# A change to a kernel

A Trainium2 kernel in Tile for eight cores. Each change is traced through the code before it is run; then its result is given, and at the end why.

## The inputs

From the reference program:

~~~python
D_MODEL = 1024
BATCH = 1
SEQ = 1024
DEPTH = 1
HEAD_DIM = 64
POOL_WINDOWS = (2, 4, 8, 16)
POOL_GROUP_DIM = D_MODEL // 16
POOL_DIM = len(POOL_WINDOWS) * POOL_GROUP_DIM
ATTN_GROUPS = ((128, 1), (512, 4), (2048, 16))
N_ATTN_HEADS = (D_MODEL - POOL_DIM) // HEAD_DIM
HEADS_PER_GROUP = N_ATTN_HEADS // len(ATTN_GROUPS)
ATTN_DIM = N_ATTN_HEADS * HEAD_DIM
D_MIX = POOL_DIM + ATTN_DIM
D_IN = POOL_DIM + 3 * ATTN_DIM
D_FF = 64 * int(math.ceil(8 * D_MODEL / (3 * 64)))
RMS_EPS = 1e-6
kernel_name = "hymba_pool_dilated_alibi_macaron"
_drawn_inputs = setup_float32
def setup_float32(seed: int = 0) -> dict:
    key = jax.random.key(0)
    ks = jax.random.split(key, 20)
    f32 = jnp.float32
    def nrm(k, shape, fan_in):
        return jax.random.normal(k, shape, f32) * (fan_in ** -0.5)
    def gain(k, n):
        return 1.0 + 0.02 * jax.random.normal(k, (DEPTH, n), f32)
    return {
        "x": jax.random.normal(ks[0], (BATCH, SEQ, D_MODEL), f32),
        "g_ffn1_pre": gain(ks[1], D_MODEL),
        "w1_gate": nrm(ks[2], (DEPTH, D_MODEL, D_FF), D_MODEL),
        "w1_up": nrm(ks[3], (DEPTH, D_MODEL, D_FF), D_MODEL),
        "w1_down": nrm(ks[4], (DEPTH, D_FF, D_MODEL), D_FF),
        "g_ffn1_post": gain(ks[5], D_MODEL),
        "g_mix_pre": gain(ks[6], D_MODEL),
        "w_in": nrm(ks[7], (DEPTH, D_MODEL, D_IN), D_MODEL),
        "w_pool_lin": nrm(ks[8], (DEPTH, len(POOL_WINDOWS), POOL_GROUP_DIM, POOL_GROUP_DIM), POOL_GROUP_DIM),
        "pool_scale": gain(ks[9], POOL_DIM),
        "w_out": nrm(ks[10], (DEPTH, D_MIX, D_MODEL), D_MIX),
        "g_mix_post": gain(ks[11], D_MODEL),
        "g_ffn2_pre": gain(ks[12], D_MODEL),
        "w2_gate": nrm(ks[13], (DEPTH, D_MODEL, D_FF), D_MODEL),
        "w2_up": nrm(ks[14], (DEPTH, D_MODEL, D_FF), D_MODEL),
        "w2_down": nrm(ks[15], (DEPTH, D_FF, D_MODEL), D_FF),
        "g_ffn2_post": gain(ks[16], D_MODEL),
    }
def setup_float32(seed=0):
    import zlib
    import numpy as np
    out = dict(_drawn_inputs(seed))
    spreads = {}
    factors = {'g_ffn1_pre': 3.802,
     'g_ffn1_post': 5.631,
     'g_mix_pre': 3.698,
     'pool_scale': 12.003,
     'g_mix_post': 11.96,
     'g_ffn2_pre': 20.5,
     'g_ffn2_post': 36.563}
    for name, (base, spread) in spreads.items():
        noise = np.random.default_rng([zlib.crc32(name.encode()), seed]).standard_normal(out[name].shape)
        drawn = base * np.exp(spread * noise) if base else spread * noise
        out[name] = __import__('jax').numpy.asarray(drawn.astype(out[name].dtype))
    for name, factor in factors.items():
        out[name] = (out[name] * factor).astype(out[name].dtype)
    return out
def setup_inputs():
    return {k: jnp.asarray(v).astype(jnp.bfloat16) for k, v in setup_float32(0).items()}
~~~

## The kernel

This version passes the check below.

~~~python
import numpy as np
import ml_dtypes
from concourse import mybir
import concourse.bass as bass
from concourse.replica_groups import get_cc_xor_peer_info, get_hbm_peer
BF = mybir.dt.bfloat16
F32 = mybir.dt.float32
ALU = mybir.AluOpType
ACT = mybir.ActivationFunctionType
GROUPS = [list(range(8))]
FF = 1376
PIECES = [(0, 256), (256, 640), (640, 1024), (1024, 1376)]
FCH = [(i * 128, min(FF, i * 128 + 128)) for i in range(11)]
NEG = -1e30
WARM0 = 14
FZ = 304
def input_shard_spec():
    return {
        "x": (None, ("core_a", "core_b"), None),
        "w1_gate": (None, None, "hbm"),
        "w1_up": (None, None, "hbm"),
        "w1_down": (None, "hbm", None),
        "w2_gate": (None, None, "hbm"),
        "w2_up": (None, None, "hbm"),
        "w2_down": (None, "hbm", None),
        "w_pool_lin": (None, "core_a", None, None),
        "pool_scale": (None, "core_a"),
    }
def seg0(b):
    return min(max(2 * b - 1, 0), 12)
def rank_tables():
    bias = np.full((8, 128, 2, 2, 768), NEG, np.float32)
    pool = np.zeros((8, 128, 2, 2, 256), np.float32)
    slopes = [2.0 ** (-8.0 * (i + 1) / 12) for i in range(12)]
    p = np.arange(128)
    for r in range(8):
        jj, sg = r // 4, r % 4
        for jp in range(2):
            j = 2 * jj + jp
            w = 2 ** (j + 1)
            for h in range(2):
                iq = 128 * h + p
                t = 4 * iq + sg
                b = 4 * h + p // 32
                m0 = np.array([seg0(x) for x in b])
                tk = 64 * m0[:, None] + np.arange(256)[None, :]
                d = np.abs(tk - t[:, None])
                bias[r, :, h, jp, 0:256] = np.where(d <= 64, -slopes[j] * d * 8, NEG)
                ik = np.arange(256)[None, :]
                d = np.abs(ik - iq[:, None])
                bias[r, :, h, jp, 256:512] = np.where(d <= 64, -slopes[4 + j] * 4 * d * 8, NEG)
                bias[r, :, h, jp, 512:768] = np.where(d % 4 == 0, -slopes[8 + j] * 4 * d * 8, NEG)
            for i in range(256):
                t = 4 * i + sg
                b = i // 32
                lo = min(max(t - w // 2, 0), 1024)
                hi = min(max(t - w // 2 + w, 0), 1024)
                m0 = seg0(b)
                for tk in range(lo, hi):
                    kk = tk - 64 * m0
                    pool[r, kk % 128, jp, kk // 128, i] += 1.0 / (hi - lo)
                kk = t - 64 * m0
                pool[r, kk % 128, jp, kk // 128, i] -= 1.0
    tab = np.concatenate([bias.reshape(8, 128, 3072), pool.reshape(8, 128, 1024)], axis=2)
    return tab.reshape(1024, 4096).astype(ml_dtypes.bfloat16)
def kernel(tc, ins, outs):
    nc = tc.nc
    out = outs[0][0]
    tab = nc.inline_tensor(rank_tables(), "rank_tab")
    idt = nc.inline_tensor(np.eye(128, dtype=ml_dtypes.bfloat16), "ident")
    sel_np = np.concatenate([np.tile(np.eye(t), (128 // t, 128 // t)) for t in (64, 32)], axis=1)
    selt = nc.inline_tensor(sel_np.astype(np.float32), "sel_tab")
    V, S, PE, GP = nc.vector, nc.scalar, nc.tensor, nc.gpsimd
    with (
        tc.sbuf_pool(name="wp", bufs=1) as wp,
        tc.sbuf_pool(name="cp", bufs=1) as cp,
        tc.sbuf_pool(name="ap", bufs=2) as ap,
        tc.manual_schedule(),
    ):
        psums = [tc.psum_pool(name="mm", bufs=5), tc.psum_pool(name="aux", bufs=2), tc.psum_pool(name="st", bufs=1)]
        mmp, auxp, stp = [q.__enter__() for q in psums]
        x_in = ins["x"][0]
        xs = cp.tile([128, 2, 1024], BF, name="xs", tag="A")
        apar = nc.scalar.partition_id() % 2
        nc.scalar.dma_start(out=xs[:, 0, :], in_=x_in[bass.ds(apar * 128, 128), :])
        nc.scalar.dma_start(out=xs[:, 1, :], in_=x_in[bass.ds(128 - apar * 128, 128), :])
        S.preload_act_table_set("natural_log_exp_and_others")
        ones = cp.tile([128, 512], BF, name="ones")
        V.memset(ones[:], 1.0)
        eps = cp.tile([128, 1], F32, name="eps")
        V.memset(eps[:], 1e-6)
        wl = cp.tile([128, 128], BF, name="wl")
        V.memset(wl[:], 0.0)
        g0b = cp.tile([128, 1024], BF, name="g0b", tag="act")
        ident = cp.tile([128, 128], BF, name="ident")
        nc.sync.dma_start(out=ident[:], in_=idt[:, :])
        nc.sync.dma_start(out=g0b[:], in_=ins["g_ffn1_pre"][0:1, :].to_broadcast([128, 1024]))
        pid = nc.sync.partition_id()
        def warm(dst, n, k):
            for _ in range(k):
                PE.matmul(dst, ones[:, 0:128], ones[:, 0:n], start=True, stop=True)
        wt = auxp.tile([128, 512], F32, name="wt", tag="aux")
        warm(wt[:], 512, WARM0)
        tick = cp.tile([1, 64], BF, name="tick")
        ticks = [0]
        hist = []
        def load(dst, src, lag=None):
            if lag and len(hist) % 2 == 0:
                pace(hist[-lag])
            nc.sync.dma_start(out=dst, in_=src)
            hist.append(dst[0:1, 0, 0:1] if len(dst.shape) == 3 else dst[0:1, 0:1])
        def pace(ap_):
            n = ticks[0]
            ticks[0] += 1
            nc.sync.dma_start(out=tick[0:1, n : n + 1], in_=ap_)
        last = {}
        gall = cp.tile([33, 128], BF, name="gall")
        def load_gu(pre, n, lst, lag=None, hold=None):
            a, b = PIECES[n]
            for key in ("gate", "up"):
                flat = wp.tile([128, 8 * (b - a) + (32 if n == 3 else 0)], BF, name=f"{pre}{key}{n}", tag=f"{key}{n}")
                t = flat[:, 0 : 8 * (b - a)].rearrange("p (c f) -> p c f", c=8)
                if pre == "w2" and n == 3:
                    GP.memset(flat[:, 8 * (b - a) :], 0.0)
                    last[key] = flat
                src = ins[f"{pre}_{key}"][0].rearrange("(c p) f -> p c f", p=128)
                for c0 in (0, 4):
                    d, v = t[:, c0 : c0 + 4, :], src[:, c0 : c0 + 4, a:b]
                    if hold is not None and key == "up":
                        hold.append((d, v, lag))
                    else:
                        load(d, v, lag)
                lst[key].append(t)
        def load_down(pre, lst, lag=None):
            for f, (a, b) in enumerate(FCH):
                t = wp.tile([128, 1024], BF, name=f"{pre}down{f}", tag=f"down{f}")
                lst["down"].append(t)
                load(t[0 : b - a, :], ins[f"{pre}_down"][0][a:b, :], lag)
        w1 = {"gate": [], "up": [], "down": []}
        w2 = {"gate": [], "up": [], "down": []}
        for n in range(4):
            load_gu("w1", n, w1)
            if n == 1:
                for q, k in enumerate(["g_ffn1_post", "g_mix_pre", "g_mix_post", "g_ffn2_pre"]):
                    nc.sync.dma_start(out=gall[8 * q : 8 * q + 8, :], in_=ins[k][0].rearrange("(c p) -> c p", p=128))
                nc.sync.dma_start(out=gall[32:33, :], in_=ins["pool_scale"][:, :])
        load_down("w1", w1)
        wz = []
        for n in range(5):
            t = wp.tile([128, 8, 512], BF, name=f"wz{n}", tag=f"wz{n}")
            wz.append(t)
            src = ins["w_in"][0].rearrange("(c p) f -> p c f", p=128)
            lag = 4 if n >= 2 else None
            if n < 4:
                for c0 in (0, 2, 4, 6):
                    load(t[:, c0 : c0 + 2, :], src[:, c0 : c0 + 2, 256 + 512 * n : 768 + 512 * n], lag)
            else:
                for c0 in (0, 4):
                    load(t[:, c0 : c0 + 4, 0:256], src[:, c0 : c0 + 4, 2304:2560], lag)
                    load(t[:, c0 : c0 + 4, 256:512], src[:, c0 : c0 + 4, 0:256], lag)
        rt = cp.tile([128, 4096], BF, name="rt")
        for q in range(4):
            load(rt[:, 1024 * q : 1024 * q + 1024], tab[bass.ds(pid * 128, 128), 1024 * q : 1024 * q + 1024], 3)
        for jp in range(2):
            nc.sync.dma_start(out=wl[64 * jp : 64 * jp + 64, 64 * jp : 64 * jp + 64], in_=ins["w_pool_lin"][0, jp])
        wo = []
        def load_wo(a, b):
            for k in range(a, b):
                t = wp.tile([128, 1024], BF, name=f"wo{k}", tag=f"down{k}")
                if k == 4:
                    GP.tensor_copy(t[0:1, 0:2], zrq[0:1, 0, 1, 0:2])
                load(t[:], ins["w_out"][0][128 * k : 128 * k + 128, :], 4)
                wo.append(t)
        load_wo(0, 4)
        sel = cp.tile([128, 2, 128], F32, name="sel")
        nc.sync.dma_start(out=sel[:], in_=selt[:, :].rearrange("p (a b) -> p a b", a=2))
        gt = cp.tile([128, 768], BF, name="gt")
        for T, w0 in ((64, 0), (32, 512)):
            W = 8 * T
            for q in range(128 // T):
                nc.sync.dma_start(out=gt[T * q : T * q + T, w0 : w0 + W], in_=ins["g_ffn2_post"][0:1, W * q : W * q + W].to_broadcast([T, W]))
        p1 = cp.tile([128, 2, 8, 64], BF, name="p1", tag="p")
        r1 = cp.tile([128, 2, 8, 64], BF, name="r1")
        zrq = cp.tile([128, 8, 2, 144], BF, name="zrq")
        zrv = cp.tile([128, 8, 2, 160], BF, name="zrv")
        ms = cp.tile([128, 8, 4, 32], BF, name="ms")
        mr = cp.tile([128, 8, 4, 32], BF, name="mr")
        h2s = cp.tile([128, 2, 8, 64], BF, name="h2s")
        h2r = cp.tile([128, 2, 8, 64], BF, name="h2r")
        def piece_of(f):
            a, b = FCH[f]
            pi = next(i for i, (pa, pb) in enumerate(PIECES) if pa <= a < pb)
            return pi, a - PIECES[pi][0], b - a
        def gate_up256(w, hT, dst):
            def mms(pg, f, es, which=(0, 1)):
                pi, o, m = piece_of(f)
                rhs = hT[:, es, :, :, :].rearrange("p e u c t -> p (e u) c t")
                for k in which:
                    wt_ = (w["gate"], w["up"])[k]
                    lo = 256 * k + 128 * es.start
                    for c in range(8):
                        PE.matmul(pg[0:m, lo : lo + 128 * (es.stop - es.start)], wt_[pi][:, c, o : o + m], rhs[:, :, c, :], start=(c == 0), stop=(c == 7))
            def evac(pg, f):
                m = piece_of(f)[2]
                sg = ap.tile([128, 256], BF, name="sg", bufs=3)
                S.activation(sg[0:m, :], pg[0:m, 0:256], ACT.Silu)
                V.tensor_tensor(dst[0:m, f].rearrange("p a b -> p (a b)"), sg[0:m, :], pg[0:m, 256:512], ALU.mult)
            pgs = [mmp.tile([128, 512], F32, name="pg", tag="mm") for _ in range(2)]
            for k in range(2):
                for f in range(2):
                    mms(pgs[f], f, slice(0, 1), (k,))
            for f in range(2):
                mms(pgs[f], f, slice(1, 2))
                evac(pgs[f], f)
            for f in range(2, 11):
                pg = mmp.tile([128, 512], F32, name="pg", tag="mm")
                mms(pg, f, slice(0, 2))
                evac(pg, f)
        FG = [(0, 4), (4, 8), (8, 10), (10, 11)]
        def gu_mm(w, rhs, grp, mid=None):
            pg = mmp.tile([128, 512], F32, name="pg", tag="mm")
            for n, f in enumerate(range(*grp)):
                if mid and n == 1:
                    mid()
                pi, o, m = piece_of(f)
                for q, key in ((0, "gate"), (1, "up")):
                    lo = 256 * q + 64 * n
                    for c in range(8):
                        lhsT = w[key][pi][:, c, o : o + m] if m == 128 else last[key][:, 352 * c + o : 352 * c + o + 128]
                        PE.matmul(pg[:, lo : lo + 64], lhsT, rhs[:, c, :], start=(c == 0), stop=(c == 7))
            return pg
        def gu_ev(pg, grp, dst, e, u, r=None):
            k = grp[1] - grp[0]
            m = piece_of(grp[0])[2]
            v = pg[0:m, :].rearrange("p (q f t) -> p q f t", q=2, f=4)[:, :, 0:k, :]
            if r is not None:
                t = ap.tile([128, 2, 4, 64], BF, name="gut")
                V.tensor_tensor(t[0:m, :, 0:k], v, r[0:m].unsqueeze(1).unsqueeze(1).to_broadcast([m, 2, k, 64]), ALU.mult)
                v = t[0:m, :, 0:k, :]
            sg = ap.tile([128, 256], BF, name="sg", bufs=3)
            sgv = sg[0:m, :].rearrange("p (f t) -> p f t", f=4)[:, 0:k, :]
            S.activation(sgv, v[:, 0], ACT.Silu)
            V.tensor_tensor(dst[0:m, grp[0] : grp[1], e, 64 * u : 64 * u + 64], sgv, v[:, 1], ALU.mult)
        def down(w, act, e, lo, n, between=None):
            pt = mmp.tile([128, 512], F32, name="pt", tag="mm")
            for c in range(8):
                if between and c in between:
                    between[c]()
                for f, (a, b) in enumerate(FCH):
                    PE.matmul(
                        pt[:, c * n : (c + 1) * n],
                        w["down"][f][0 : b - a, 128 * c : 128 * c + 128],
                        act[0 : b - a, f, e, lo : lo + n],
                        start=(f == 0),
                        stop=(f == 10),
                    )
            return pt[:, 0 : 8 * n].rearrange("p (c t) -> p c t", c=8)
        HV = (slice(0, 4), slice(4, 8))
        def square(y, sq=None, hv=slice(0, 8)):
            if sq is None:
                sq = ap.tile([128, 8, y.shape[2]], BF, name=f"sq{y.shape[2]}", tag="sq")
            S.activation(sq[:, hv], y[:, hv], ACT.Square)
            return sq
        def rstd(sq, tag):
            n = sq.shape[2]
            pst = stp.tile([128, 64], F32, name="pst", tag="st")
            for c in range(8):
                PE.matmul(pst[:, 0:n], ones[:, 0:128], sq[:, c, :], start=(c == 0), stop=(c == 7))
            l = ap.tile([128, n], F32, name=f"lnv{n}", tag="lnv")
            S.activation(l[:], pst[:, 0:n], ACT.Ln, scale=1.0 / 1024, bias=eps[:])
            r = ap.tile([128, n], BF, name=f"rr{n}{tag}", tag="rr" + tag)
            S.activation(r[:], l[:], ACT.Exp, scale=-0.5)
            return r
        def bc(r, k=8):
            return r[:].unsqueeze(1).to_broadcast([128, k, r.shape[1]])
        def gained(y, gain, name):
            n = y.shape[2]
            t = ap.tile([128, 8, n], BF, name=f"{name}{n}", tag=name)
            V.tensor_tensor(t[:], y, gain[:, :, 0:n], ALU.mult)
            return t
        def residual(yg, r, res, dst):
            V.tensor_tensor(yg[:], yg[:], bc(r), ALU.mult)
            V.tensor_tensor(dst, yg[:], res, ALU.add)
        with tc.collective(replica_groups=GROUPS, shared_outs=[r1[:], zrq[:], zrv[:], mr[:], h2r[:]], sems=9) as cc:
            sems = list(cc.sems)
            def pair_send(dst, src):
                sem = sems.pop(0)
                for arm in tc.SwitchCoreId([mybir.EngineType.Pool], n=128):
                    pr = get_hbm_peer(arm.pa)
                    cc.remote_dma(dst, src, remote_sem=sem, pid=pr.peer_pid, routing_id=pr.peer_routing_id, dma_engine_mask=pr.peer_dma_mask)
                cc.wait_inc(sem, 16, acquire=[dst])
            def bcast(dst, src, **kw):
                sem = sems.pop(0)
                inc = cc.remote_dma_broadcast_einops(dst, src, remote_sem=sem, **kw)
                cc.wait_inc(sem, inc, acquire=[dst])
            hT = cp.tile([128, 2, 2, 8, 64], BF, name="hT", tag="C")
            xT = cp.tile([128, 2, 8, 64], BF, name="xT")
            rs = cp.tile([128, 2], F32, name="rs")
            ss = cp.tile([128, 2], F32, name="ss")
            hs = cp.tile([128, 2, 1024], BF, name="hs", tag="B")
            sqs = cp.tile([128, 1024], BF, name="sqs", tag="vtu")
            def transposed(src, dst, cp_):
                tp = auxp.tile([128, 1024], BF, name="tp", tag="aux")
                for c in range(8):
                    PE.transpose(tp[:, 128 * c : 128 * c + 128], src[:, 128 * c : 128 * c + 128], ident[:])
                for u in range(2):
                    cp_(
                        dst(u).rearrange("p c (s i) -> p c s i", s=4),
                        tp[:].rearrange("p (c u i s) -> p u c s i", c=8, u=2, s=4)[:, u],
                    )
            S.activation(sqs[:], xs[:, 0, :], ACT.Square, accum_out=ss[:, 0:1])
            V.tensor_tensor(hs[:, 0, :], xs[:, 0, :], g0b[:], ALU.mult)
            V.tensor_tensor_reduce(hs[:, 1, :], xs[:, 1, :], xs[:, 1, :], 1.0, 0.0, ALU.mult, ALU.add, ss[:, 1:2])
            for e in range(2):
                S.activation(rs[:, e : e + 1], ss[:, e : e + 1], ACT.Ln, scale=1.0 / 1024, bias=eps[:])
                S.activation(rs[:, e : e + 1], rs[:, e : e + 1], ACT.Exp, scale=-0.5)
            V.tensor_scalar(hs[:, 0, :], hs[:, 0, :], rs[:, 0:1], None, ALU.mult)
            V.tensor_tensor(hs[:, 1, :], xs[:, 1, :], g0b[:], ALU.mult)
            V.tensor_scalar(hs[:, 1, :], hs[:, 1, :], rs[:, 1:2], None, ALU.mult)
            for e in range(2):
                transposed(hs[:, e, :], lambda u: hT[:, e, u], (S.copy, V.tensor_copy)[e])
            S.preload_act_table_set("silu_and_others")
            act1 = cp.tile([128, 11, 2, 128], BF, name="act1", tag="act")
            gate_up256(w1, hT, act1)
            S.preload_act_table_set("natural_log_exp_and_others")
            gs = cp.tile([128, 33], F32, name="gs")
            gp = auxp.tile([128, 1024], BF, name="gp", tag="aux")
            PE.transpose(gp[:, 0:33], gall[0:33, :], ident[0:33, 0:33])
            V.tensor_copy(gs[:], gp[:, 0:33])
            G = [None]
            for n in range(4):
                t = cp.tile([128, 8, 64], BF, name=f"G{n}")
                (V if n < 2 else GP).tensor_scalar(t[:], gs[:, 8 * n : 8 * n + 8].unsqueeze(2).to_broadcast([128, 8, 64]), 0.5 if n == 0 else 1.0, None, ALU.mult)
                G.append(t)
            transposed(xs[:, 0, :], lambda u: xT[:, u], V.tensor_copy)
            def send_partner(w, act, u, ps, rs_):
                pt = down(w, act, 1, 64 * u, 64)
                S.copy(ps[:, u], pt)
                pair_send(rs_[:, u], ps[:, u])
            def own_sum(w, act, lo, n, rs_, between=None):
                pt = down(w, act, 0, lo, n, between)
                y = ap.tile([128, 8, n], BF, name=f"y{n}", tag="y")
                sq = None
                o = lo % 64
                for hv in HV:
                    V.tensor_tensor(y[:, hv], pt[:, hv], rs_[:, lo // 64, hv, o : o + n], ALU.add)
                    sq = square(y, sq, hv)
                return y, sq
            x1 = cp.tile([128, 2, 8, 64], BF, name="x1")
            zq = cp.tile([128, 2, 8, 144], BF, name="zq", tag="A")
            zv = cp.tile([128, 2, 8, 160], BF, name="zv", tag="act")
            QK = [(256, 0), (512, 1), (768, 2), (1024, 5), (1280, 3), (1536, 4)]
            VU = [(1792, 3), (2048, 0), (2304, 1), (0, 2)]
            uv = cp.tile([128, 2, 8, 2, 64], BF, name="uv", tag="B")
            cl5 = cp.tile([128, 5, 8, 2, 16], BF, name="cl5")
            def chunk(dst, col, xg):
                col = (col - 256) % 2560
                for c in range(8):
                    PE.matmul(dst, wz[col // 512][:, c, col % 512 : col % 512 + 128], xg[:, c, :], start=(c == 0), stop=(c == 7))
            def qk_mm(xg, between):
                pts = [mmp.tile([128, 512], F32, name="pq", tag="mm") for _ in range(2)]
                for k, (col, n) in enumerate(QK):
                    if k in between:
                        between[k]()
                    for jj in range(2):
                        chunk(pts[jj][:, 64 * n : 64 * n + 64], col + 128 * jj, xg)
                return pts
            def vu_mm(xg, items, pt=None):
                if pt is None:
                    pt = auxp.tile([128, 512], F32, name="pvu", tag="aux")
                for col, n in items:
                    for jj in range(2):
                        chunk(pt[:, 256 * jj + 64 * n : 256 * jj + 64 * n + 64], col + 128 * jj, xg)
                return pt
            def spread(dst, src, r, nc_, nf, copy=True):
                V.tensor_tensor(
                    dst[:, :, 0 : 16 * nc_].rearrange("p s (n i) -> p s n i", n=nc_),
                    src[:, 0 : 64 * nc_].rearrange("p (n s i) -> p s n i", n=nc_, s=4),
                    r[:].rearrange("p (s i) -> p s i", s=4).unsqueeze(2).to_broadcast([128, 4, nc_, 16]),
                    ALU.mult,
                )
                lo, hi = 16 * nc_, 16 * nc_ + 64 * nf
                V.tensor_tensor(
                    dst[:, 0, lo:hi].rearrange("p (n i s) -> p n i s", n=nf, s=4),
                    src[:, 64 * nc_ : 64 * (nc_ + nf)].rearrange("p (n s i) -> p n i s", n=nf, s=4),
                    r[:].rearrange("p (s i) -> p i s", s=4).unsqueeze(1).to_broadcast([128, nf, 16, 4]),
                    ALU.mult,
                )
                if copy:
                    V.tensor_copy(dst[:, 1:4, lo:hi], dst[:, 0, lo:hi].unsqueeze(1).to_broadcast([128, 3, hi - lo]))
            def qk_ev(u, pts, r):
                for jj in range(2):
                    spread(zq[:, u, 4 * jj : 4 * jj + 4, :], pts[jj], r, 5, 1)
                bcast(zrq[:, :, u, :], zq[:, u], rearrange="R p S f -> S p R f")
            def vu_ev(u, pt, r):
                for jj in range(2):
                    spread(zv[:, u, 4 * jj : 4 * jj + 4, :], pt[:, 256 * jj : 256 * jj + 256], r, 2, 2, copy=False)
                v = zv[:, u].rearrange("p (j s) f -> p j s f", j=2)[:, :, :, 32:160]
                V.tensor_copy(v[:, :, 1:4], v[:, :, 0:1].to_broadcast([128, 2, 3, 128]))
                bcast(zrv[:, :, u, :], zv[:, u], rearrange="R p S f -> S p R f")
            def q_stage(u):
                V.tensor_copy(cl5[:, 0:3, :, u, :], zrq[:, :, u, 0:48].rearrange("p r (n i) -> p n r i", n=3))
            x1n = cp.tile([128, 2, 8, 64], BF, name="x1n")
            def x1_natural(u):
                GP.tensor_copy(x1n[:, u].rearrange("p c (i s) -> p c i s", s=4), x1[:, u].rearrange("p c (s i) -> p c i s", s=4))
            def v_stage(u):
                GP.tensor_copy(uv[:, 0, :, u, :], zrv[:, :, u, 32:96])
                GP.tensor_copy(cl5[:, 3:5, :, u, :], zrv[:, :, u, 0:32].rearrange("p r (n i) -> p n r i", n=2))
            send_partner(w1, act1, 0, p1, r1)
            y0, sq0 = own_sum(w1, act1, 0, 64, r1)
            yg0 = gained(y0[:], G[1], "yg")
            send_partner(w1, act1, 1, p1, r1)
            ra0 = rstd(sq0, "a")
            residual(yg0, ra0, xT[:, 0], x1[:, 0])
            xg0 = gained(x1[:, 0], G[2], "xg")
            sqb0 = square(x1[:, 0])
            y1, sq1 = own_sum(w1, act1, 64, 64, r1)
            yg1 = gained(y1[:], G[1], "yg")
            rb0 = rstd(sqb0, "b")
            hold = []
            def chain_1a():
                ra1 = rstd(sq1, "a")
                residual(yg1, ra1, xT[:, 1], x1[:, 1])
                hold.append(gained(x1[:, 1], G[2], "xg"))
                hold.append(square(x1[:, 1]))
            def chain_1b():
                hold.append(rstd(hold[1], "c"))
            pq0 = qk_mm(xg0, {2: chain_1a})
            qk_ev(0, pq0, rb0)
            pv0 = vu_mm(xg0, VU[0:2])
            chain_1b()
            xg1, _, rb1 = hold
            pq1 = qk_mm(xg1, {})
            qk_ev(1, pq1, rb1)
            vu_mm(xg0, VU[2:4], pv0)
            vu_ev(0, pv0, rb0)
            pv1 = vu_mm(xg1, VU)
            q_stage(0)
            q_stage(1)
            vu_ev(1, pv1, rb1)
            load_wo(4, 8)
            held = []
            load_gu("w2", 0, w2, 4)
            load_gu("w2", 1, w2, 4, held)
            def v_stage2(u):
                GP.tensor_copy(uv[:, 1, :, u, :], zrv[:, :, u, 96:160])
            KO = [80, 48, 64]
            zseg = zrq[:].rearrange("p r u f -> p (r u) f")
            m0s = sorted({seg0(b) for b in range(8)} | {seg0(b) + 2 for b in range(8)})
            vidx = {m: n for n, m in enumerate(m0s)}
            nv = len(m0s)
            uvf = uv[:].rearrange("p n r u t -> p n (r u t)")
            clf = cl5[:].rearrange("p n r u t -> p n (r u t)")
            vt = cp.tile([128, nv + 4, 128], BF, name="vt", tag="C")
            ut = cp.tile([128, nv, 128], BF, name="ut", tag="vtu")
            for q in reversed(psums):
                q.__exit__(None, None, None)
            psums = [tc.psum_pool(name="sc", bufs=2), tc.psum_pool(name="ta", bufs=4)]
            scp, tap = [q.__enter__() for q in psums]
            def scores(h, jp, fill=0):
                sl = slice(64 * jp, 64 * jp + 64)
                ps = scp.tile([128, 1024], F32, name="ps", tag="ps")
                warm(ps[:, 768:1024], 256, fill)
                for bb in range(4):
                    b = 4 * h + bb
                    PE.matmul(ps[32 * bb : 32 * bb + 32, 0:256], clf[sl, 0, 32 * b : 32 * b + 32], zseg[sl, seg0(b) : seg0(b) + 4, KO[0] : KO[0] + 64], start=True, stop=True)
                PE.matmul(ps[:, 256:512], clf[sl, 1, 128 * h : 128 * h + 128], zseg[sl, :, KO[1] : KO[1] + 16], start=True, stop=True)
                PE.matmul(ps[:, 512:768], clf[sl, 2, 128 * h : 128 * h + 128], zseg[sl, :, KO[2] : KO[2] + 16], start=True, stop=True)
                sb = ap.tile([128, 768], F32, name="sb")
                mx = ap.tile([128, 1], F32, name="mx")
                o = (h * 2 + jp) * 768
                V.tensor_tensor_reduce(sb[:], ps[:, 0:768], rt[:, o : o + 768], -0.125, 3e38, ALU.add, ALU.min, mx[:])
                return sb, mx
            def expo(sm):
                sb, mx = sm
                pb = ap.tile([128, 768], BF, name="pb", bufs=4)
                den = ap.tile([128, 1], F32, name="den")
                S.activation(pb[:], sb[:], ACT.Exp, scale=-1.0, bias=mx[:], accum_out=den[:])
                return pb, den
            def normalize(pd):
                pb, den = pd
                rd = ap.tile([128, 1], F32, name="rd")
                V.reciprocal(rd[:], den[:])
                V.tensor_scalar(pb[:], pb[:], rd[:], None, ALU.mult)
            def p_transposed(pd, cp_):
                pb, _ = pd
                pp = tap.tile([128, 1024], BF, name="pp", tag="ta")
                for k in range(6):
                    PE.transpose(pp[:, 128 * k : 128 * k + 128], pb[:, 128 * k : 128 * k + 128], ident[:])
                pT = ap.tile([128, 6, 128], BF, name="pT", bufs=4)
                cp_(pT[:], pp[:, 0:768].rearrange("p (k q) -> p k q", k=6))
                return pT
            def lin_u(part, cp_):
                ms_ = m0s[4 * part : 4 * part + 4]
                pu = tap.tile([128, 512], F32, name="pu", tag="ta")
                for q, m in enumerate(ms_):
                    PE.matmul(pu[:, 128 * q : 128 * q + 128], uvf[:, 0, 64 * m : 64 * m + 128], wl[:], start=True, stop=True)
                cp_(ut[:, 4 * part : 4 * part + len(ms_), :], pu[:, 0 : 128 * len(ms_)].rearrange("p (n d) -> p n d", d=128))
            VS = [uvf[:, 1, 64 * m : 64 * m + 128] for m in m0s] + [clf[:, 3 + g, 128 * k : 128 * k + 128] for g in range(2) for k in range(2)]
            def values(a, b, cp_):
                pv = tap.tile([128, 1024], BF, name="pv", tag="ta")
                for q in range(a, b):
                    PE.transpose(pv[:, 128 * (q - a) : 128 * (q - a) + 128], VS[q], ident[:])
                cp_(vt[:, a:b, :], pv[:, 0 : 128 * (b - a)].rearrange("p (n d) -> p n d", d=128))
            def pooled(po):
                for jp in range(2):
                    sl = slice(64 * jp, 64 * jp + 64)
                    for b in range(8):
                        for k in range(2):
                            vi = vidx[seg0(b) + 2 * k]
                            pc0 = 3072 + (jp * 2 + k) * 256 + 32 * b
                            PE.matmul(po[sl, 32 * b : 32 * b + 32], ut[:, vi, sl], rt[:, pc0 : pc0 + 32], start=(k == 0), stop=(k == 1))
                S.activation(ms[:, :, 0, :], po.rearrange("p (r i) -> p r i", r=8), ACT.Copy, scale=gs[:, 32:33])
            def mixed(h, PT, po, cp_):
                po = po.rearrange("p (a b) -> p a b", a=3)
                for jp in range(2):
                    sl = slice(64 * jp, 64 * jp + 64)
                    for bb in range(4):
                        b = 4 * h + bb
                        for k in range(2):
                            vi = vidx[seg0(b) + 2 * k]
                            PE.matmul(po[sl, 0, 32 * bb : 32 * bb + 32], vt[:, vi, sl], PT[jp][:, k, 32 * bb : 32 * bb + 32], start=(k == 0), stop=(k == 1))
                    for g in range(2):
                        for k in range(2):
                            PE.matmul(po[sl, 1 + g, :], vt[:, nv + 2 * g + k, sl], PT[jp][:, 2 + 2 * g + k, :], start=(k == 0), stop=(k == 1))
                cp_(ms[:, 4 * h : 4 * h + 4, 1:4, :], po.rearrange("p n (r i) -> p r n i", r=4))
            a00 = scores(0, 0, 3)
            a01 = scores(0, 1)
            a00 = expo(a00)
            for u in range(2):
                v_stage(u)
            for u in range(2):
                v_stage2(u)
            x1_natural(0)
            x1_natural(1)
            wt = tap.tile([128, 512], F32, name="wt", tag="ta")
            warm(wt[:], 512, 3)
            a10 = scores(1, 0)
            a01 = expo(a01)
            normalize(a00)
            warm(wt[:], 512, 1)
            a11 = scores(1, 1)
            lin_u(0, S.copy)
            a10 = expo(a10)
            normalize(a01)
            lin_u(1, V.tensor_copy)
            t00 = p_transposed(a00, V.tensor_copy)
            a11 = expo(a11)
            values(0, 8, S.copy)
            normalize(a10)
            t01 = p_transposed(a01, V.tensor_copy)
            lin_u(2, S.copy)
            normalize(a11)
            t10 = p_transposed(a10, V.tensor_copy)
            values(8, 15, S.copy)
            t11 = p_transposed(a11, V.tensor_copy)
            pp = tap.tile([128, 512], F32, name="ppo", tag="ta")
            pooled(pp[:, 0:256])
            pm = scp.tile([128, 1024], F32, name="pm", tag="ps")
            mixed(0, [t00, t01], pm[:, 0:384], V.tensor_copy)
            pm = scp.tile([128, 1024], F32, name="pm", tag="ps")
            mixed(1, [t10, t11], pm[:, 0:384], S.copy)
            bcast(mr[:], ms[:], rearrange="R p S n i -> S p R n i")
            GP.tensor_copy(held[0][0][0:1, 0, 0:2], ms[0:1, 4, 3, 0:2])
            for args in held:
                load(*args)
            for n in range(2, 4):
                load_gu("w2", n, w2, 4)
            for q in reversed(psums):
                q.__exit__(None, None, None)
            psums = [tc.psum_pool(name="mm2", bufs=5), tc.psum_pool(name="aux2", bufs=2), tc.psum_pool(name="st2", bufs=1)]
            mmp, auxp, stp = [q.__enter__() for q in psums]
            x2 = cp.tile([128, 2, 8, 64], BF, name="x2")
            act2 = cp.tile([128, 11, 2, 128], BF, name="act2", tag="act")
            def w_out(u, between=None):
                def rhs_of(n, jj):
                    return mr[:, 4 * jj : 4 * jj + 4, n, 16 * u : 16 * u + 16].rearrange("p s i -> p i s")
                sq = ap.tile([128, 8, 64], BF, name="sqo", tag="sq")
                yg = ap.tile([128, 8, 64], BF, name="ygo", tag="yg")
                pts = []
                for half in range(2):
                    if half and between:
                        between()
                    pt = mmp.tile([128, 512], F32, name="pt", tag="mm")
                    pts.append(pt[:, 0:256].rearrange("p (c t) -> p c t", c=4))
                    for c in range(4 * half, 4 * half + 4):
                        for k in range(8):
                            n, jj = k // 2, k % 2
                            PE.matmul(pt[:, 64 * (c % 4) : 64 * (c % 4) + 64], wo[k][:, 128 * c : 128 * c + 128], rhs_of(n, jj), start=(k == 0), stop=(k == 7))
                    S.activation(sq[:, HV[half]], pts[half], ACT.Square)
                def gains():
                    for half in range(2):
                        V.tensor_tensor(yg[:, HV[half]], pts[half], G[3][:, HV[half]], ALU.mult)
                return sq, yg, gains
            wt = mmp.tile([128, 512], F32, name="wt", tag="mm")
            warm(wt[:], 512, 5)
            sq0, yg0, gn0 = w_out(0)
            gn0()
            hold = []
            def chain_a0():
                ra0 = rstd(sq0, "a")
                residual(yg0, ra0, x1n[:, 0], x2[:, 0])
                hold.append(gained(x2[:, 0], G[4], "xg"))
            sq1, yg1, gn1 = w_out(1, chain_a0)
            wt = mmp.tile([128, 512], F32, name="wt", tag="mm")
            warm(wt[:], 512, 4)
            hold.append(square(x2[:, 0]))
            xg0, sqb0 = hold
            gn1()
            rb0 = rstd(sqb0, "b")
            ra1 = rstd(sq1, "a")
            V.tensor_tensor(h2s[:, 0], xg0[:], bc(rb0), ALU.mult)
            pair_send(h2r[:, 0], h2s[:, 0])
            V.tensor_tensor(yg1[:], yg1[:], bc(ra1), ALU.mult)
            V.tensor_tensor(x2[:, 1], yg1[:], x1n[:, 1], ALU.add)
            xg1 = gained(x2[:, 1], G[4], "xg")
            sqb1 = square(x2[:, 1])
            pgs = [gu_mm(w2, xg0, FG[0])]
            rb1 = rstd(sqb1, "c")
            V.tensor_tensor(h2s[:, 1], xg1[:], bc(rb1), ALU.mult)
            S.preload_act_table_set("silu_and_others")
            for n, grp in enumerate(FG):
                if n:
                    pgs.append(gu_mm(w2, xg0, grp))
                gu_ev(pgs[n], grp, act2, 0, 0, rb0)
            pair_send(h2r[:, 1], h2s[:, 1])
        p2 = cp.tile([128, 2, 512], BF, name="p2", tag="p")
        r2 = cp.tile([128, 2, 512], BF, name="r2")
        xr = cp.tile([128, 2, 512], BF, name="xr", tag="B")
        PARTS = [(0, 64, 0), (64, 32, 0), (96, 32, 256)]
        ev = [wp.tile([128, 8, 512], BF, name=f"ev{q}", tag=f"wz{q}") for q in range(3)]
        GP.tensor_scalar(gt[:], gt[:], 0.5, None, ALU.mult)
        fs = [ev[q][:, 0, 0 : 8 * n] for q, (lo, n, o) in enumerate(PARTS)]
        for q, (lo, n, o) in enumerate(PARTS):
            GP.memset(ev[q][:, :, 0 : 8 * n], 0.0)
        load_down("w2", w2, 5)
        def tok_down(pt, e, lo, T, stop, mid=None):
            W = 8 * T
            for f, (a, b) in enumerate(FCH):
                if mid and f == 4:
                    mid()
                for q in range(128 // T):
                    PE.matmul(
                        pt[T * q : T * q + T, 0:W],
                        act2[0 : b - a, f, e, lo : lo + T],
                        w2["down"][f][0 : b - a, W * q : W * q + W],
                        start=(f == 0),
                        stop=(stop and f == 10),
                    )
        def own_part(q, mid=None):
            lo, T, _ = PARTS[q]
            pt = mmp.tile([128, 512], F32, name="pt", tag="mm")
            tok_down(pt, 0, lo, T, False, mid)
            return pt
        def partner_part(u):
            pt = mmp.tile([128, 512], F32, name="pt", tag="mm")
            for lo, T, o in PARTS[:1] if u == 0 else PARTS[1:]:
                tok_down(pt[:, o : o + 8 * T], 1, lo, T, True)
            S.copy(p2[:, u], pt[:])
        def res_tokens(q):
            lo, T, o = PARTS[q]
            C = T // 16
            tp = auxp.tile([128, 1024], BF, name="tp", tag="aux")
            for c in [C * k + c for c in range(C) for k in range(128 // T)]:
                k = c // C
                PE.transpose(
                    tp[T * k : T * k + T, 128 * (c % C) : 128 * (c % C) + 128], x2[:, lo // 64, c, lo % 64 : lo % 64 + T], ident[:]
                )
            V.tensor_copy(xr[:, lo // 64, o : o + 8 * T], tp[:, 0 : 8 * T])
        with tc.collective(replica_groups=GROUPS, shared_outs=[r2[:]] + [e_[:] for e_ in ev], sems=5) as cc:
            sems = list(cc.sems)
            def gather0(q):
                lo, T, _ = PARTS[q]
                W = 8 * T
                sem = sems.pop(0)
                for arm in tc.SwitchCoreId([mybir.EngineType.Pool], n=128):
                    r = arm.logical % 8
                    if r == 0:
                        inc = sum(get_cc_xor_peer_info(arm.logical + z, z, node_id_4=arm.node_id_4).peer_dma_mask.bit_count() for z in range(1, 8))
                        cc.wait_inc(sem, inc, acquire=[ev[q][:]])
                    else:
                        to = get_cc_xor_peer_info(arm.logical, r, node_id_4=arm.node_id_4)
                        cc.remote_dma(
                            ev[q][:, r, 0:W], fs[q], remote_sem=sem, pid=to.peer_pid, routing_id=to.peer_routing_id,
                            dma_engine_mask=to.peer_dma_mask,
                        )
                ov = out.rearrange("(r p) d -> p r d", p=128)[lo : lo + T]
                for k in range(128 // T):
                    eng = nc.scalar if q == 2 and k % 2 else nc.sync
                    eng.dma_start(out=ov[:, :, W * k : W * k + W], in_=ev[q][T * k : T * k + T, :, 0:W])
            def chain(q, pt):
                lo, T, o = PARTS[q]
                W, u, h = 8 * T, lo // 64, (0 if T == 64 else 1)
                PE.matmul(pt[:, 0:W], ident[:], r2[:, u, o : o + W], start=False, stop=True)
                sj = ap.tile([128, 512], BF, name="sj", tag="sq")
                ssq = ap.tile([128, 1], F32, name="ssq")
                S.activation(sj[:, 0:W], pt[:, 0:W], ACT.Square, accum_out=ssq[:])
                yg = ap.tile([128, 512], BF, name="ygt", tag="yg")
                V.tensor_tensor(yg[:, 0:W], pt[:, 0:W], gt[:, 512 * h : 512 * h + W], ALU.mult)
                def rest():
                    pst = stp.tile([128, 64], F32, name="pst", tag="st")
                    PE.matmul(pst[:, 0:1], sel[:, h, :], ssq[:], start=True, stop=True)
                    l = ap.tile([128, 1], F32, name="lt")
                    S.activation(l[:], pst[:, 0:1], ACT.Ln, scale=1.0 / 1024, bias=eps[:])
                    r = ap.tile([128, 1], F32, name="rt1")
                    S.activation(r[:], l[:], ACT.Exp, scale=-0.5)
                    V.scalar_tensor_tensor(fs[q], yg[:, 0:W], r[:], xr[:, u, o : o + W], ALU.mult, ALU.add)
                    gather0(q)
                return rest
            for n, grp in enumerate(FG):
                gu_ev(gu_mm(w2, h2r[:, 0], grp), grp, act2, 1, 0)
                if n < 3:
                    res_tokens(n)
            S.preload_act_table_set("natural_log_exp_and_others")
            partner_part(0)
            pair_send(r2[:, 0], p2[:, 0])
            pt0 = own_part(0)
            pgs = [gu_mm(w2, h2r[:, 1], FG[0])]
            rest0 = chain(0, pt0)
            pgs.append(gu_mm(w2, h2r[:, 1], FG[1], rest0))
            S.preload_act_table_set("silu_and_others")
            for n, grp in enumerate(FG):
                if n > 1:
                    pgs.append(gu_mm(w2, h2r[:, 1], grp))
                gu_ev(pgs[n], grp, act2, 1, 1)
            for n, grp in enumerate(FG):
                gu_ev(gu_mm(w2, h2s[:, 1], grp), grp, act2, 0, 1)
                if n == 0:
                    partner_part(1)
                    pair_send(r2[:, 1], p2[:, 1])
            S.preload_act_table_set("natural_log_exp_and_others")
            pt1 = own_part(1)
            rest1 = chain(1, pt1)
            pt2 = own_part(2, rest1)
            rest2 = chain(2, pt2)
            wt = mmp.tile([128, 512], F32, name="wt", tag="mm")
            warm(wt[:], 512, 2)
            rest2()
        for q in reversed(psums):
            q.__exit__(None, None, None)
~~~

## The check

Each version is built for the chip and then run in the instruction-level simulator with its race detector on. The run must end, and the outputs must be finite and agree with the reference within bounds. A version can fail by a data race, a semaphore race, a deadlock, NaN or inf, wrong values, a read of memory that it has not written, or a refusal by the build. The simulator fills memory that was never written with NaN and refuses most reads of bytes that still belong to an earlier tile. Tile gives a tile its slot at its first write; tiles of one tag take their slots in the order in which the code first writes them, while other ready work may be reordered; a deadlock over slots is found when the kernel is built. The race detector takes semaphore waits and drains, with what follows from them, as order. Queue order serves between TensorE's matmuls and transposes, except in the row-tile case below; on another engine it does not order a compute instruction's write after an earlier compute instruction's read, whatever the distance. It also counts as data races, when nothing orders them, two engines on one PSUM bank and 32-partition quadrant, reads included; two matmuls from different row tiles of one tiling mode into one bank and quadrant; and two Pool instructions in which different Q7 cores both read or both write the same 16 partitions, the cores being counted from each operand's start partition. A wait on an engine's compute instruction covers its earlier compute instructions. Most reads of SBUF or PSUM bytes last written under another tensor's name are refused, padding included.

## Change 1, to the kernel above

~~~diff
--- before.py
+++ after.py
@@ -217,11 +217,11 @@
                 mms(pg, f, slice(0, 2))
                 evac(pg, f)
         FG = [(0, 4), (4, 8), (8, 10), (10, 11)]
-        def gu_mm(w, rhs, grp, mid=None):
+        def gu_mm(w, rhs, grp, mid={}):
             pg = mmp.tile([128, 512], F32, name="pg", tag="mm")
             for n, f in enumerate(range(*grp)):
-                if mid and n == 1:
-                    mid()
+                if n in mid:
+                    mid[n]()
                 pi, o, m = piece_of(f)
                 for q, key in ((0, "gate"), (1, "up")):
                     lo = 256 * q + 64 * n
@@ -294,7 +294,7 @@
                 inc = cc.remote_dma_broadcast_einops(dst, src, remote_sem=sem, **kw)
                 cc.wait_inc(sem, inc, acquire=[dst])
             hT = cp.tile([128, 2, 2, 8, 64], BF, name="hT", tag="C")
-            xT = cp.tile([128, 2, 8, 64], BF, name="xT")
+            xT = cp.tile([128, 2, 8, 64], BF, name="xT", tag="xT")
             rs = cp.tile([128, 2], F32, name="rs")
             ss = cp.tile([128, 2], F32, name="ss")
             hs = cp.tile([128, 2, 1024], BF, name="hs", tag="B")
@@ -400,7 +400,7 @@
                 bcast(zrv[:, :, u, :], zv[:, u], rearrange="R p S f -> S p R f")
             def q_stage(u):
                 V.tensor_copy(cl5[:, 0:3, :, u, :], zrq[:, :, u, 0:48].rearrange("p r (n i) -> p n r i", n=3))
-            x1n = cp.tile([128, 2, 8, 64], BF, name="x1n")
+            x1n = cp.tile([128, 2, 8, 64], BF, name="x1n", tag="xT")
             def x1_natural(u):
                 GP.tensor_copy(x1n[:, u].rearrange("p c (i s) -> p c i s", s=4), x1[:, u].rearrange("p c (s i) -> p c i s", s=4))
             def v_stage(u):
@@ -533,6 +533,8 @@
                 v_stage2(u)
             x1_natural(0)
             x1_natural(1)
+            x1g = ap.tile([128, 8, 64], BF, name="x1g", bufs=1)
+            GP.tensor_tensor(x1g[:], x1n[:, 0], G[4][:], ALU.mult)
             wt = tap.tile([128, 512], F32, name="wt", tag="ta")
             warm(wt[:], 512, 3)
             a10 = scores(1, 0)
@@ -579,11 +581,11 @@
                 yg = ap.tile([128, 8, 64], BF, name="ygo", tag="yg")
                 pts = []
                 for half in range(2):
-                    if half and between:
-                        between()
                     pt = mmp.tile([128, 512], F32, name="pt", tag="mm")
                     pts.append(pt[:, 0:256].rearrange("p (c t) -> p c t", c=4))
                     for c in range(4 * half, 4 * half + 4):
+                        if c == 2 and between:
+                            between()
                         for k in range(8):
                             n, jj = k // 2, k % 2
                             PE.matmul(pt[:, 64 * (c % 4) : 64 * (c % 4) + 64], wo[k][:, 128 * c : 128 * c + 128], rhs_of(n, jj), start=(k == 0), stop=(k == 7))
@@ -596,33 +598,35 @@
             warm(wt[:], 512, 5)
             sq0, yg0, gn0 = w_out(0)
             gn0()
-            hold = []
+            ygg = ap.tile([128, 8, 64], BF, name="ygg", bufs=1)
+            V.tensor_tensor(ygg[:], yg0[:], G[4][:], ALU.mult)
+            xg0 = ap.tile([128, 8, 64], BF, name="xg0", tag="xg")
+            rs2 = {}
             def chain_a0():
                 ra0 = rstd(sq0, "a")
+                V.tensor_tensor(ygg[:], ygg[:], bc(ra0), ALU.mult)
+                V.tensor_tensor(xg0[:], ygg[:], x1g[:], ALU.add)
                 residual(yg0, ra0, x1n[:, 0], x2[:, 0])
-                hold.append(gained(x2[:, 0], G[4], "xg"))
+            def hook(key, sq, tag):
+                def f():
+                    rs2[key] = rstd(sq, tag)
+                return f
             sq1, yg1, gn1 = w_out(1, chain_a0)
-            wt = mmp.tile([128, 512], F32, name="wt", tag="mm")
-            warm(wt[:], 512, 4)
-            hold.append(square(x2[:, 0]))
-            xg0, sqb0 = hold
+            sqb0 = square(x2[:, 0])
             gn1()
-            rb0 = rstd(sqb0, "b")
-            ra1 = rstd(sq1, "a")
+            pgs = [gu_mm(w2, xg0, FG[0], {1: hook("a1", sq1, "a"), 3: hook("b0", sqb0, "b")})]
+            ra1, rb0 = rs2["a1"], rs2["b0"]
+            V.tensor_tensor(yg1[:], yg1[:], bc(ra1), ALU.mult)
+            V.tensor_tensor(x2[:, 1], yg1[:], x1n[:, 1], ALU.add)
+            sqb1 = square(x2[:, 1])
             V.tensor_tensor(h2s[:, 0], xg0[:], bc(rb0), ALU.mult)
             pair_send(h2r[:, 0], h2s[:, 0])
-            V.tensor_tensor(yg1[:], yg1[:], bc(ra1), ALU.mult)
-            V.tensor_tensor(x2[:, 1], yg1[:], x1n[:, 1], ALU.add)
             xg1 = gained(x2[:, 1], G[4], "xg")
-            sqb1 = square(x2[:, 1])
-            pgs = [gu_mm(w2, xg0, FG[0])]
-            rb1 = rstd(sqb1, "c")
-            V.tensor_tensor(h2s[:, 1], xg1[:], bc(rb1), ALU.mult)
+            pgs.append(gu_mm(w2, xg0, FG[1], {2: hook("b1", sqb1, "c")}))
+            V.tensor_tensor(h2s[:, 1], xg1[:], bc(rs2["b1"]), ALU.mult)
             S.preload_act_table_set("silu_and_others")
-            for n, grp in enumerate(FG):
-                if n:
-                    pgs.append(gu_mm(w2, xg0, grp))
-                gu_ev(pgs[n], grp, act2, 0, 0, rb0)
+            for n in range(2):
+                gu_ev(pgs[n], FG[n], act2, 0, 0, rb0)
             pair_send(h2r[:, 1], h2s[:, 1])
         p2 = cp.tile([128, 2, 512], BF, name="p2", tag="p")
         r2 = cp.tile([128, 2, 512], BF, name="r2")
@@ -707,27 +711,40 @@
                     V.scalar_tensor_tensor(fs[q], yg[:, 0:W], r[:], xr[:, u, o : o + W], ALU.mult, ALU.add)
                     gather0(q)
                 return rest
-            for n, grp in enumerate(FG):
-                gu_ev(gu_mm(w2, h2r[:, 0], grp), grp, act2, 1, 0)
-                if n < 3:
-                    res_tokens(n)
+            def g_step(u, e, grp):
+                if e:
+                    gu_ev(gu_mm(w2, h2r[:, u], grp), grp, act2, 1, u)
+                elif u:
+                    gu_ev(gu_mm(w2, h2s[:, u], grp), grp, act2, 0, u)
+                else:
+                    gu_ev(gu_mm(w2, xg0, grp), grp, act2, 0, 0, rb0)
+            g_step(1, 0, FG[0])
+            g_step(0, 1, FG[0])
+            res_tokens(0)
+            g_step(0, 1, FG[1])
+            res_tokens(1)
+            g_step(0, 0, FG[2])
+            g_step(0, 0, FG[3])
+            res_tokens(2)
+            g_step(0, 1, FG[2])
+            g_step(0, 1, FG[3])
             S.preload_act_table_set("natural_log_exp_and_others")
             partner_part(0)
             pair_send(r2[:, 0], p2[:, 0])
             pt0 = own_part(0)
             pgs = [gu_mm(w2, h2r[:, 1], FG[0])]
             rest0 = chain(0, pt0)
-            pgs.append(gu_mm(w2, h2r[:, 1], FG[1], rest0))
+            pgs.append(gu_mm(w2, h2r[:, 1], FG[1], {1: rest0}))
             S.preload_act_table_set("silu_and_others")
             for n, grp in enumerate(FG):
                 if n > 1:
                     pgs.append(gu_mm(w2, h2r[:, 1], grp))
                 gu_ev(pgs[n], grp, act2, 1, 1)
-            for n, grp in enumerate(FG):
-                gu_ev(gu_mm(w2, h2s[:, 1], grp), grp, act2, 0, 1)
-                if n == 0:
-                    partner_part(1)
-                    pair_send(r2[:, 1], p2[:, 1])
+            g_step(1, 0, FG[2])
+            partner_part(1)
+            pair_send(r2[:, 1], p2[:, 1])
+            g_step(1, 0, FG[1])
+            g_step(1, 0, FG[3])
             S.preload_act_table_set("natural_log_exp_and_others")
             pt1 = own_part(1)
             rest1 = chain(1, pt1)
~~~

### Trace

1. The hunks in order.
 - `gu_mm`: `mid` becomes a dict keyed by loop index.
 - `xT` gets tag "xT" and `x1n` joins it (pool `cp`, bufs=1).
 - New `x1g` on Pool (pool `ap`, one slot).
 - `w_out`: `between` moves from half 1 to c == 2 in half 0.
 - Second half of the first collective: new `ygg`, `xg0` in tag "xg", `rstd` calls moved inside `gu_mm` as hooks, a warm block removed, and only FG[0] and FG[1] of (e=0, u=0) evacuated.
 - Second collective: `g_step` reorders the gate/up groups, `rest0` becomes `{1: rest0}`, and `partner_part(1)` moves.

2. `gu_mm`. `if n in mid: mid[n]()` with the default `{}` never fires, and the dict is not mutated. FG[0] is range(0, 4), so n runs 0..3 and keys 1 and 3 both fire. FG[1] is range(4, 8), so key 2 fires at f = 6. `{1: rest0}` on FG[1] fires at n = 1, as the old test did. No call still passes a bare function to `gu_mm`; `own_part(2, rest1)` uses the separate `mid` of `tok_down`. Hence `rs2["a1"]`, `rs2["b0"]` and `rs2["b1"]` exist when read.

3. Shared slot of `xT` and `x1n`: both are [128,2,8,64] bf16, 2048 bytes per partition. Can `x1n` be written while `xT` is still read? The readers of `xT` are the final adds of `residual(yg0, ra0, xT[:, 0], x1[:, 0])` and its u = 1 twin in `chain_1a`. The first write is `GP.tensor_copy(x1n[:, u]..., x1[:, u]...)`, much later, and it reads the `x1` that those same VectorE adds produced. The wait for that data therefore also covers the `xT` read, and the slot release asks for it too. No later line names `xT`: phase two uses `x1n`.

4. `GP.tensor_tensor(x1g[:], x1n[:, 0], G[4][:], ALU.mult)`. All operands are SBUF bf16 [128,8,64] starting at partition 0, so GpSimd may take them and each Q7 core stays in its own 16 partitions. `x1n[:, 0]` was written by `x1_natural(0)`. `G[4]` is the n = 3 tile (g_ffn2_pre, factor 1.0) written on Pool. Both dependencies are tracked by tile.
 Space: `x1g` 1024 + `ygg` 1024 − the separate `x1n` slot 2048 = 0 bytes.

5. `w_out(1, chain_a0)`. c == 2 occurs once, in half 0, so `chain_a0` runs between c = 1 and c = 2, between finished column groups. Its matmuls go to `pst` in "st2", a different bank from `pt`; ScalarE reads only that bank. Could PE deadlock? `pst` needs `sq0`, whose two squares precede on ScalarE and read the banks of w_out(0), already filled. It closes.

6. Algebra of `xg0`. `ygg = yg0*G4`, times ra0, plus `x1g = x1n*G4`, equals (yg0*ra0 + x1n)*G4, which is x2[:, 0]*G4. All three are in natural token order, and the gain is constant over tokens. Only a bf16 rounding or two is added.
 VectorE hazards: `residual` overwrites `yg0`, which `V.tensor_tensor(ygg[:], yg0[:], ...)` reads. Is the write ordered after that read? The in-place `ygg` multiply waits on that instruction for its data and sits ahead of `residual`, so the order stands.

7. Tag "sq", two slots: sq0, sq1, sqb0, sqb1. sqb0 takes sq0's slot, whose reader is the `rstd` in `chain_a0`, issued earlier. sqb1 takes sq1's slot, whose reader is hook a1 at n = 1 of FG[0]; `sqb1 = square(x2[:, 1])` comes after the whole `gu_mm`. The `sj` tiles later follow sqb0, read by hook b0, and sqb1, read by hook b1. No first write precedes the reads it depends on in program order.

8. Cross-engine walk for a cycle.
 - ScalarE: squares of sq0; Ln/Exp a0; squares of sq1; sqb0; Ln/Exp a1; Ln/Exp b0; sqb1; Ln/Exp b1; silu load; evacuations.
 - VectorE: gn0, ygg, chain_a0, gn1, yg1 work, x2[:, 1], h2s[:, 0], xg1, h2s[:, 1].
 - PE: w_out(1) with a0, FG[0] n = 0 (needs xg0), a1 (needs sq1), n = 1 and 2, b0 (needs sqb0), n = 3, FG[1] with b1 (needs sqb1).

 sqb1 needs x2[:, 1], which needs ra1, and that was fed by hook a1 before FG[1]. The single `pst` slot is freed by each Ln before the next hook needs it. No cycle appears.

9. Banks of tag "mm", five slots: wt 0, w_out(0) halves 1 and 2, w_out(1) halves 3 and 4, pg FG[0] in 0, pg FG[1] in 1. Slot 1 is read by the squares and by gn0, both issued earlier. `gu_ev` of both groups then frees 0 and 1, and the next `g_step` takes slot 2. Hooks write only "st2", so an open `pg` bank has no second engine on it before `gu_ev`.

10. Tiles carried into the second collective. `xg0` lives in "xg" (two slots); only `xg1` is allocated after it, so it survives to `g_step(0, 0, FG[3])`. `rb0` is in tag "rrb", with no later allocation. `h2s[:, 1]` is written in full before `g_step(1, 0, FG[0])`; the remote send only reads it.

11. Coverage of `act2`.
 - (e0, u0): FG[0], FG[1] in the first collective, FG[2], FG[3] before `own_part(0)`.
 - (e1, u0): four groups before `partner_part(0)`.
 - (e1, u1): the loop of four before `partner_part(1)`.
 - (e0, u1): FG[0] first, then FG[2], FG[1], FG[3] before `own_part(1)`.

 Every chunk is written once before its reader. FG[3] reads `last[key]`, whose 32 padding columns are memset. `res_tokens` 0..2 are all called before their chains, and x2 is complete by then. The two "aux" slots are drained by VectorE copies in order.

12. Semaphores. First collective: r1 twice, zrq twice, zrv twice, mr, h2r twice = 9. Second: r2 twice and three gathers = 5. Each pop is still unique and the order is the same on all cores. Pool's wait for h2r needs only the peer's send, reached without anything from the second collective.

13. Activation tables: Ln/Exp of b1 precede the silu load, every `g_step` before `partner_part(0)` uses Silu, and the exp set is reloaded before `chain(0, pt0)`. Square and copy steps are not moved into a new hazard.

14. Weighing: no fault was found. The riskiest new access is `x1n` written into the slot of `xT`; it closes because `x1_natural` reads the `x1` produced by the very adds that last read `xT`. The next is the long life of `xg0`, closed by the absence of a third later "xg" tile. The forecast is that the check passes.

Verdict before the run: it passes the check (chance of passing: 88 in 100).

### Result

The version passed the check.

## Why change 1 passed

A near version was refused by the build:

~~~text
ValueError: Not enough space for pool "ap" with 33.125 kb per partition, max_allocated=0 in MemoryType.SB. There was 31.34375 kb per partition left
Pool allocated at kernel.py:87
~~~

From that version to this one:

~~~diff
--- before.py
+++ after.py
@@ -295,5 +295,5 @@
                 cc.wait_inc(sem, inc, acquire=[dst])
             hT = cp.tile([128, 2, 2, 8, 64], BF, name="hT", tag="C")
-            xT = cp.tile([128, 2, 8, 64], BF, name="xT")
+            xT = cp.tile([128, 2, 8, 64], BF, name="xT", tag="xT")
             rs = cp.tile([128, 2], F32, name="rs")
             ss = cp.tile([128, 2], F32, name="ss")
@@ -401,5 +401,5 @@
             def q_stage(u):
                 V.tensor_copy(cl5[:, 0:3, :, u, :], zrq[:, :, u, 0:48].rearrange("p r (n i) -> p n r i", n=3))
-            x1n = cp.tile([128, 2, 8, 64], BF, name="x1n")
+            x1n = cp.tile([128, 2, 8, 64], BF, name="x1n", tag="xT")
             def x1_natural(u):
                 GP.tensor_copy(x1n[:, u].rearrange("p c (i s) -> p c i s", s=4), x1[:, u].rearrange("p c (s i) -> p c i s", s=4))
~~~

The place nearest to breaking is SBUF space. The change adds `x1g` and `ygg`, each `[128, 8, 64]` bf16 with `bufs=1`: 1024 bytes per partition apiece, 2048 together. The code's tiles of pool "ap" then add up to 33.125 KiB, the message's own figure. The near version kept `xT` and `x1n` in two slots of 2048 bytes, and the build stopped with 31.34375 kb left: 1.78125 KiB (1824 bytes) short. Giving both `tag="xT"` in `cp` with `bufs=1` frees 2048 bytes, leaving 33.34375 KiB, so "ap" fits with 224 bytes to spare. The rule comes from the message and the code: tiles of one tag share `bufs` slots, and a pool must fit in what is left.

The shared slot must also be safe in time. `xT` is last read by the two `residual(..., xT[:, u], x1[:, u])` adds. `x1n` is first written by `x1_natural`, which reads the `x1` those adds wrote, and the slot's release waits for both readers. No later line names `xT`. The reordered groups still fill every chunk of `act2` before its reader, and the passing run confirms that nothing in them races or hangs.

On a chip. No chip run of this version is shown, and a pass in the simulator leaves that open.

The trace in hindsight. The forecast was right. Step 4 with step 3 decided it: the two new tiles cost 1024 + 1024 bytes, the shared slot returns 2048, and the slot changes hands only after the last read of `xT`. One sentence is loosely worded, without effect on the forecast: step 12 speaks of "Pool's wait for h2r", but `cc.wait_inc` as called here only declares the count to come and itself holds no engine; among what waits are the later reads of `h2r`, the TensorE matmuls of `g_step(0, 1, ...)` and of the later groups that take `h2r[:, 1]`. Step 4 gave the net change as 0 but not how close the limit is; the message shows 1824 bytes lacking without the sharing, so 224 spare with it. The pass settles, for the simulator, the doubts about the `pst` hooks (steps 5 and 8), the life of `xg0` (step 10) and the coverage of `act2` (step 11).

To carry over. When a change adds tiles to one pool and pays for them by making two tiles of another share a slot, add up both in bytes per partition against what is left, then show that the last read of the first does not wait, by data or by queue order, for the second tile's first write.
